# A change to a kernel

A Trainium2 kernel in raw Bass. Each change is traced through the code before it is run; then its result is given, and at the end why.

## The inputs

From the reference program:

~~~python
D_MODEL = 1024
BATCH = 1
SEQ = 256
DEPTH = 2
N_Q_HEADS = 16
N_KV_HEADS = 2
HEAD_DIM = 64
WINDOW = 128
ATT_BLOCK = 128
GLA_HEADS = 4
GLA_DK = 128
GLA_DV = 256
GLA_RANK = 16
GLA_GATE_NORMALIZER = 16.0
GLA_CHUNK = 16
D_FF = 2816
N_MOD = 9
EPS = 1e-6
ATT_Q_W = N_Q_HEADS * HEAD_DIM
ATT_KV_W = N_KV_HEADS * HEAD_DIM
GLA_K_W = GLA_HEADS * GLA_DK
GLA_V_W = GLA_HEADS * GLA_DV
IN_SPLIT_SIZES = (ATT_Q_W, ATT_KV_W, ATT_KV_W, GLA_K_W, GLA_K_W, GLA_V_W, GLA_RANK, GLA_V_W, D_MODEL, D_MODEL)
IN_COLS = ATT_Q_W + 2 * ATT_KV_W + 2 * GLA_K_W + 2 * GLA_V_W + GLA_RANK + 2 * D_MODEL
kernel_name = 'hybrid_swa_gla_macaron_adaln'
_drawn_inputs = setup_inputs
def setup_inputs(seed: int = 0) -> dict:
    key = jax.random.key(seed)
    ks = jax.random.split(key, 20)
    def w(k, shape, fan_in, gain=1.0):
        return jax.random.normal(k, shape, jnp.float32) * (gain * fan_in ** -0.5)
    def norm_gain(k, shape):
        return 1.0 + 0.02 * jax.random.normal(k, shape, jnp.float32)
    L = DEPTH
    return {
        'x': jax.random.normal(ks[0], (BATCH, SEQ, D_MODEL), jnp.float32),
        'c': jax.random.normal(ks[1], (BATCH, D_MODEL), jnp.float32),
        'ada_w': w(ks[2], (L, D_MODEL, N_MOD * D_MODEL), D_MODEL, 0.5),
        'ada_b': 0.02 * jax.random.normal(ks[3], (L, N_MOD * D_MODEL), jnp.float32),
        'norm1': norm_gain(ks[4], (L, D_MODEL)),
        'ffn1_w_in': w(ks[5], (L, D_MODEL, 2 * D_FF), D_MODEL),
        'ffn1_w_out': w(ks[6], (L, D_FF, D_MODEL), D_FF),
        'norm_mix': norm_gain(ks[7], (L, D_MODEL)),
        'mix_w_in': w(ks[8], (L, D_MODEL, IN_COLS), D_MODEL),
        'attn_sinks': jax.random.normal(ks[9], (L, N_Q_HEADS), jnp.float32),
        'gla_w_gate': w(ks[10], (L, GLA_RANK, GLA_K_W), GLA_RANK),
        'gla_b_gate': 0.1 * jax.random.normal(ks[11], (L, GLA_K_W), jnp.float32),
        'gla_out_norm': norm_gain(ks[12], (L, GLA_DV)),
        'mix_w_out': w(ks[13], (L, D_MODEL, D_MODEL), D_MODEL),
        'norm2': norm_gain(ks[14], (L, D_MODEL)),
        'ffn2_w_in': w(ks[15], (L, D_MODEL, 2 * D_FF), D_MODEL),
        'ffn2_w_out': w(ks[16], (L, D_FF, D_MODEL), D_FF),
        'final_norm': norm_gain(ks[17], (D_MODEL,)),
    }
def setup_inputs(seed=0):
    import zlib
    import numpy as np
    out = dict(_drawn_inputs(seed))
    spreads = {}
    factors = {'norm1': 8.0,
     'norm_mix': 8.0,
     'attn_sinks': 64.0,
     'gla_b_gate': 7.801,
     'gla_out_norm': 8.0,
     'norm2': 8.0,
     'final_norm': 8.115}
    for name, (base, spread) in spreads.items():
        noise = np.random.default_rng([zlib.crc32(name.encode()), seed]).standard_normal(out[name].shape)
        drawn = base * np.exp(spread * noise) if base else spread * noise
        out[name] = __import__('jax').numpy.asarray(drawn.astype(out[name].dtype))
    for name, factor in factors.items():
        out[name] = (out[name] * factor).astype(out[name].dtype)
    return out
~~~

## The kernel

This version passes the check below. Parts that the changes do not touch are left out, as marked.

~~~python
from contextlib import ExitStack
import concourse.bass as bass
from concourse import mybir
F32 = mybir.dt.float32
F32R = mybir.dt.float32r
I32 = mybir.dt.int32
ALU = mybir.AluOpType
ACT = mybir.ActivationFunctionType
AX_X = mybir.AxisListType.X
P = 128
L = 2
D = 1024
KD = D // P
SEQ = 256
T = SEQ // P
D_FF = 2816
FC = 256
NJ = D_FF // FC
HEADS, DH, GROUP = 16, 64, 8
GH, DK, DV, RANK = 4, 128, 256, 16
CH = 16
NC = P // CH
EPS = 1e-6
MASKED = -1e30
RSQRT_SEED = float(0x5F3759DF)
UNIT = 2048
KA = 4
QKV0 = RANK + 2 * 128
N_CHUNK = 13
MIX_UNITS = 2 * N_CHUNK + KD // 2
NS = 3
MQ = MIX_UNITS // NS
FFN_UNITS = (NJ, NJ, NJ - 1)
NSEQ = [2 * n + MQ for n in FFN_UNITS]
ADA_W = 3 * D
C_LKV, C_Q, C_VB, C_KB, C_QB, C_R, C_GB, C_GA = 0, 1, 3, 5, 6, 7, 9, 11
TRANSPOSED = (C_KB, C_QB, C_Q, C_Q + 1)
HEAD_ORDER = [0, 1, 2, 3, 8, 9, 10, 11, 4, 5, 6, 7, 12, 13, 14, 15]
ADA_AT = ((0, 0), (2, 2), (4, 5), (7, 8), (10, 11), (13, 14), (16, 17), (19, 20))
def mix_plan():
    steps = {
        2: [("gate_z",)], 3: [("gate_log",)], 11: [("gate_exp",), ("ks_diff", 0)], 12: [("k_turn",), ("ks_mul", 0)],
        13: [("q_exp",), ("state",)], 18: [("lin_rms", 0)],
        22: [("lin_norm", 0), ("lin_rms", 1), ("lin_norm", 1)],
    }
    for r in range(4):
        for at, what in ((14, "a"), (15, "o")):
            steps.setdefault(at + 2 * r, []).append((what, r))
        if r:
            steps.setdefault(12 + 2 * r, []).append(("ks_diff", r))
            steps.setdefault(13 + 2 * r, []).append(("ks_mul", r))
    for i in range(HEADS + 2):
        steps.setdefault(4 + i, []).insert(0, ("head", i))
    steps[4 + HEADS + 2] = [("att_norm",)] + steps.get(4 + HEADS + 2, [])
    plan = []
    for u in range(2 * N_CHUNK):
        plan.append(("unit", u))
        late = u in (11, 13)
        if u % 2 and late:
            plan.append(("evac", u // 2))
        plan += steps.get(u, [])
        if u % 2 and not late:
            plan.append(("evac", u // 2))
        plan.append(("split_lo", u + NS - 1))
        for k, (two, third) in enumerate(ADA_AT):
            plan += [("ada", k, (0, 1))] * (u == two) + [("ada", k, (2,))] * (u == third)
        plan.append(("split_hi", u + NS))
    plan.insert(plan.index(("unit", 2 * N_CHUNK - 1)) + 1, ("merge", 0))
    plan.append(("merge", 1))
    return plan
PLAN = mix_plan()
class Signal:
    def __init__(self, sem, per_layer, before=0, by=1):
        self.sem, self.per_layer, self.before, self.by = sem, per_layer, before, by
    def at(self, layer, n):
        return layer * (self.per_layer * self.by) + (n + self.before) * self.by
class Chain:
    def __init__(self, engine, sem, per_layer):
        self.engine, self.sem, self.per_layer = engine, sem, per_layer
        self.before, self.start, self.n = 0, 0, 0
    def enter(self, layer):
        self.before = self.n
        self.start, self.n = layer * self.per_layer + self.before, 0
    def leave(self):
        assert self.n == self.per_layer, (self.n, self.per_layer)
        self.start, self.n = L * self.per_layer + self.before, 0
    def link(self, ins):
        self.n += 1
        ins.then_inc(self.sem, 1)
        self.engine.wait_ge(self.sem, self.start + self.n)
NEWTON_THREES = (3.0, 12.0, 768.0)
NEWTON_SCALE = 2.0 ** 26
ACT_CHAIN, DVE_CHAIN = 2, 104
def trunk(nc, x_in, cond_in, stream0, stream1, stream2, w_last, ada_first, ada_w, ada_bias, gains, sinks, gate_w, gate_b,
          gla_gain, final_gain, out):
    w_stream = (stream0, stream1, stream2)
    with ExitStack() as ctx:
        def sb(name, shape, dt=F32):
            return ctx.enter_context(nc.sbuf_tensor(name, shape, dt))
        def signal(name, per_layer, before=0, by=1):
            return Signal(ctx.enter_context(nc.semaphore(name)), per_layer, before, by)
        w_raw = [sb(f"w_raw{s}", [P, UNIT]) for s in range(NS)]
        w_hi = [sb(f"w_hi{s}", [P, UNIT], F32R) for s in range(NS)]
        w_lo = [sb(f"w_lo{s}", [P, UNIT], F32R) for s in range(NS)]
        ada_raw = sb("ada_raw", [P, ADA_W])
        ada_acc = sb("ada_acc", [P, 3, D])
        x = sb("x", [P, T, D])
        xn = sb("xn", [P, T, D])
        h_hi = sb("h_hi", [P, KD, SEQ], F32R)
        h_lo = sb("h_lo", [P, KD, SEQ], F32R)
# ... lines 111 to 119 left out
        newton = sb("newton", [P, 2, 2])
        sink_rows = sb("sink_rows", [P, HEADS])
        gate_weight = sb("gate_weight", [RANK, GH * DK])
        gate_bias = sb("gate_bias", [P, GH])
# ... lines 124 to 126 left out
        with ExitStack() as ffn_ctx:
            silu_g = ffn_ctx.enter_context(nc.sbuf_tensor("silu_g", [P, T, FC], F32))
            hidden = ffn_ctx.enter_context(nc.sbuf_tensor("hidden", [P, T, FC], F32))
            hid_hi = ffn_ctx.enter_context(nc.sbuf_tensor("hid_hi", [P, 2, SEQ], F32R))
            hid_lo = ffn_ctx.enter_context(nc.sbuf_tensor("hid_lo", [P, 2, SEQ], F32R))
            last_raw = ffn_ctx.enter_context(nc.sbuf_tensor("last_raw", [P, UNIT], F32))
            last_hi = ffn_ctx.enter_context(nc.sbuf_tensor("last_hi", [P, UNIT], F32R))
            last_lo = ffn_ctx.enter_context(nc.sbuf_tensor("last_lo", [P, UNIT], F32R))
        with ExitStack() as first_ctx:
            ada_stage = [first_ctx.enter_context(nc.sbuf_tensor(f"ada_stage{k}", [P, 2 * D], F32)) for k in range(KD)]
            diag = [first_ctx.enter_context(nc.sbuf_tensor(f"diag{t}", [P, P], F32)) for t in range(T)]
# ... lines 138 to 159 left out
        neg_max = sb("neg_max", [P, HEADS, 2])
        row_sum = sb("row_sum", [P, HEADS, 2])
        sink_exp = sb("sink_exp", [P, HEADS, 2])
        th_buf = z_buf[:, :, :].rearrange("p h s -> p (h s)").rearrange("p (t n) -> p t n", t=T)
        ps = ctx.enter_context(nc.psum_tensor("ps", [P, 8, 512], F32))
        SUMS, HID, Y = 3, 2, 4
        SCORES, TURNED, LIN = 4, 5, 6
# ... lines 167 to 177 left out
        cond_ready = signal("cond_ready", 0)
        hi_done = [signal(f"hi_done{s}", NSEQ[s]) for s in range(NS)]
        last_hi_done = signal("last_hi_done", 2)
        squared = signal("squared", 3 * T)
# ... lines 182 to 186 left out
        act_chain = ctx.enter_context(nc.semaphore("act_chain"))
        log_done = signal("log_done", 1)
        exps_done = signal("exps_done", 3)
        evac_act = signal("evac_act", 6)
        tanh_done = signal("tanh_done", 6)
        k_state_t_done = signal("k_state_t_done", 1)
        state_done = signal("state_done", 1)
        ks_exp = signal("ks_exp", 4)
        lin_out = signal("lin_out", 4)
        lin_squared = signal("lin_squared", 4)
        probs_done = signal("probs_done", HEADS)
        probs_t_done = signal("probs_t_done", HEADS)
        att_out = signal("att_out", HEADS)
        sink_exp_done = signal("sink_exp_done", 1)
        mrg_hi_done = signal("mrg_hi_done", 2)
        lo_done = [signal(f"lo_done{s}", NSEQ[s], before=1) for s in range(NS)]
        last_lo_done = signal("last_lo_done", 2)
        diag_done = signal("diag_done", 3 * T)
        h_mod_dve = signal("h_mod_dve", 3 * T)
        h_ready = signal("h_ready", 3 * T * 2)
        hidden_done = signal("hidden_done", 2 * NJ * T)
        hid_ready = signal("hid_ready", 2 * (NJ + 1))
        x_ready = signal("x_ready", 3 * T, before=T)
        first_cleared = signal("first_cleared", 0)
        stage_used = signal("stage_used", 0)
        ada_used = signal("ada_used", 3 * KD, before=1)
        mods_ready = signal("mods_ready", 3, before=1)
        dve_chain = ctx.enter_context(nc.semaphore("dve_chain"))
        z_done = signal("z_done", 1)
        diffs_done = signal("diffs_done", 2)
        evac_dve = signal("evac_dve", 1)
        k_state_done = signal("k_state_done", 1)
        q_ready = signal("q_ready", 1)
        ks_diff = signal("ks_diff", 4)
        ks_ready = signal("ks_ready", 4)
        a_ready = signal("a_ready", 4)
        th_used = signal("th_used", 6)
        scores_read = signal("scores_read", HEADS)
        soft_ready = signal("soft_ready", HEADS)
        sink_diff = signal("sink_diff", 1)
        merged = signal("merged", 2)
        mrg_ready = signal("mrg_ready", 2)
        final_done = signal("final_done", 0)
        used = [signal(f"used{s}", NSEQ[s], before=1) for s in range(NS)]
        gu0_done = signal("gu0_done", 2 * NJ)
        hid_tr = signal("hid_tr", 2 * (NJ + 1))
        down_t0 = signal("down_t0", 2)
        last_used = signal("last_used", 2)
        y0_done = signal("y0_done", 3)
        x_tr = signal("x_tr", 3 * T * 2)
        gate_sum = signal("gate_sum", 6)
        cols_sum = signal("cols_sum", 3, before=1)
# ... lines 239 to 242 left out
        o_mm = signal("o_mm", 4)
        scores_mm = signal("scores_mm", HEADS)
        turned = signal("turned", HEADS + 1)
        mrg_tr = signal("mrg_tr", 2)
        FFN1, MIX, FFN2 = range(3)
        q0 = {FFN1: [0, 0, 0], MIX: list(FFN_UNITS), FFN2: [n + MQ for n in FFN_UNITS]}
        ffn_no = {FFN1: 0, FFN2: 1}
        MADE = 9
        CONSTS = 4
        def bank_of(c):
            return 2 * (c % 2)
        def flat(ap):
            return ap.rearrange("p a b -> p (a b)")
        def chunk_done(engine, layer, c):
            u = 2 * c + 1
            engine.wait_ge(used[u % NS].sem, used[u % NS].at(layer, q0[MIX][u % NS] + u // NS + 1))
        def half_of(buf, t, half):
            return buf[:, half * KA:(half + 1) * KA, t * P:(t + 1) * P]
        def as_tiles(ap):
            return ap.rearrange("p (k i) -> p k i", i=P)
        block = ctx.enter_context(nc.Block())
        @block.sync
        def _(sp):
            sp.dma_start(cond[:, :], cond_in).then_inc(const_in.sem, 16)
            sp.dma_start(gain_cols[:, :, :], gains).then_inc(const_in.sem, 16)
            sp.dma_start(x[:, :, :], x_in).then_inc(const_in.sem, 16)
            sp.wait_ge(first_cleared.sem, 1)
            sp.dma_start(ada_acc[0:1, 1:3, :], ada_bias[0:1, 1:3, :]).then_inc(const_in.sem, 16)
            for k in range(KD):
                sp.dma_start(ada_stage[k][:, :], ada_first[k]).then_inc(stage_in[k].sem, 16)
            def load(s, layer, q):
                sp.wait_ge(lo_done[s].sem, lo_done[s].at(layer, q))
                sp.dma_start(w_raw[s][:, :], w_stream[s][bass.ds(layer * NSEQ[s] + q, 1)].rearrange("a p n -> p (a n)"))\
                    .then_inc(raw_in[s].sem, 16)
            def load_ada(layer, n):
                sp.wait_ge(ada_used.sem, ada_used.at(layer, n))
                sp.dma_start(ada_raw[:, :], ada_w[bass.ds(layer * (3 * KD) + n, 1)].rearrange("a p n -> p (a n)"))\
                    .then_inc(ada_in.sem, 16)
            def ffn(layer, stage):
                q = q0[stage]
                for s in range(NS):
                    load(s, layer, q[s])
                load(0, layer, q[0] + 1)
# ... lines 286 to 317 left out
            for t in range(T):
                sp.wait_ge(final_done.sem, t + 1)
                sp.dma_start(out[t * P:(t + 1) * P, :], xn[:, t, :]).then_inc(out_sent.sem, 16)
            sp.wait_ge(out_sent.sem, T * 16)
        @block.gpsimd
        def _(pool):
            def seed(n):
                pool.memset(ada_acc[:, :, :], 0.0).then_inc(acc_cleared.sem, 1)
                pool.wait_ge(acc_cleared.sem, n)
                for m in range(3):
                    pool.dma_start(ada_acc[0:1, m, :], ada_bias[n:n + 1, m, :]).then_inc(seeded[m].sem, 16)
# ... lines 329 to 349 left out
        def _(act):
            chain = Chain(act, act_chain, ACT_CHAIN)
            def split_hi(s, layer, q):
                act.wait_ge(raw_in[s].sem, raw_in[s].at(layer, q + 1))
                act.wait_ge(used[s].sem, used[s].at(layer, q))
                act.activation(w_hi[s][:, :], w_raw[s][:, :], ACT.Copy).then_inc(hi_done[s].sem, 1)
            def square(layer, n, t):
                act.wait_ge(x_ready.sem, x_ready.at(layer, (n - 1) * T + t + 1))
                act.activation(xn[:, t, :], x[:, t, :], ACT.Square, accum_out=sum_sq[:, t:t + 1])\
                    .then_inc(squared.sem, 1)
            def prepare(layer, n, t):
                act.wait_ge(x_tr.sem, x_tr.at(layer, (n * T + t) * 2 + 2))
                act.wait_ge(mods_ready.sem, mods_ready.at(layer, n))
                for k in range(KA, KD):
                    last = act.activation(xn[:, t, k * P:(k + 1) * P], ps[:, 2 * t + 1, (k - KA) * P:(k - KA + 1) * P],
                                          ACT.Identity, bias=mod_shift[:, k:k + 1], scale=mod_scale[:, k:k + 1])
                last.then_inc(h_mod_act.sem, 1)
                for half, mod in enumerate((h_mod_dve, h_mod_act)):
                    act.wait_ge(mod.sem, mod.at(layer, n * T + t + 1))
                    act.activation(half_of(h_hi, t, half), as_tiles(xn[:, t, half * 512:(half + 1) * 512]), ACT.Copy)\
                        .then_inc(h_hi_done.sem, 1)
            def gate_half(layer, stage, half):
                act.wait_ge(gate_sum.sem, gate_sum.at(layer, 2 * stage + half + 1))
                act.activation(gate_row[:, half * 512:(half + 1) * 512], ps[:, SUMS, :], ACT.Copy,
                               scale=1.0 if stage == MIX else 0.5).then_inc(gate_row_done.sem, 1)
            def ffn(layer, stage):
                q, f = q0[stage], ffn_no[stage]
                def hid_part(j):
                    act.wait_ge(hid_tr.sem, hid_tr.at(layer, f * (NJ + 1) + j + 1))
                    act.wait_ge(used[2].sem, used[2].at(layer, q[2] + j))
                    act.activation(flat(hid_hi[:, :, :]), ps[:, HID, :], ACT.Copy).then_inc(hid_hi_done.sem, 1)
                def last_hid_part(t):
                    act.wait_ge(hid_tr.sem, hid_tr.at(layer, f * (NJ + 1) + NJ + t))
                    if t == 0:
                        act.wait_ge(down_t0.sem, down_t0.at(layer, f + 1))
                    else:
                        act.wait_ge(used[2].sem, used[2].at(layer, q[2] + NJ - 1))
                    act.activation(hid_hi[:, :, t * P:(t + 1) * P],
                                   ps[:, HID, :].rearrange("p (k i) -> p k i", k=2)[:, :, t * P:(t + 1) * P],
                                   ACT.Copy).then_inc(hid_hi_done.sem, 1)
                def silu(j, t, first=False):
                    if t == 0:
                        act.wait_ge(gu0_done.sem, gu0_done.at(layer, f * NJ + j + 1))
                    else:
                        act.wait_ge(used[1].sem, used[1].at(layer, q[1] + j + 1))
                    if not first:
                        act.wait_ge(hidden_done.sem, hidden_done.at(layer, (f * NJ + j) * T + t + 1 - T))
                    act.activation(silu_g[:, t, :], ps[:, t, 0:FC], ACT.Silu).then_inc(silu_done.sem, 1)
# ... lines 398 to 426 left out
            def mix(layer):
                square(layer, MIX, 1)
                prepare(layer, MIX, 1)
                for what, *arg in PLAN:
# ... lines 431 to 433 left out
                    elif what == "evac":
# ... lines 435 to 438 left out
                        if c == C_LKV:
                            act.activation(lr_t[0:RANK], ps[0:RANK, 0, 0:SEQ], ACT.Copy)
                            act.activation(k_t[:, :], ps[:, 0, SEQ:2 * SEQ], ACT.Copy)
                            act.activation(flat(v_att[:, :, :]), ps[:, 1, 0:SEQ], ACT.Copy).then_inc(evac_act.sem, 1)
                        elif c == C_KB:
                            act.activation(flat(kb_t[:, :, :]), flat(ps[:, b:b + 2, :]), ACT.Copy)\
# ... lines 445 to 477 left out
                    elif what == "state":
                        act.wait_ge(state_mm.sem, state_mm.at(layer, 1))
                        act.activation(state[:, :], flat(ps[:, LIN:LIN + 2, :]), ACT.Copy).then_inc(state_done.sem, 1)
                    elif what == "ks_diff":
                        act.wait_ge(ks_diff.sem, ks_diff.at(layer, arg[0] + 1))
                        for c in range(NC):
                            part = k_scaled[:, :, c, 0:CH * (c + 1)]
# ... lines 485 to 498 left out
                    elif what == "head":
                        i = arg[0]
                        if i < HEADS:
                            p, h = probs[i % 2], HEAD_ORDER[i]
                            act.wait_ge(soft_ready.sem, soft_ready.at(layer, i + 1))
                            act.activation(p[:, 0:2 * P], p[:, 0:2 * P], ACT.Exp, bias=neg_max[:, h, 0:1],
                                           accum_out=row_sum[:, h, 0:1])
                            act.activation(p[:, 2 * P:3 * P], p[:, 2 * P:3 * P], ACT.Exp, bias=neg_max[:, h, 1:2],
                                           accum_out=row_sum[:, h, 1:2]).then_inc(probs_done.sem, 1)
                        if 2 <= i:
                            h = HEAD_ORDER[i - 2]
                            act.wait_ge(turned.sem, turned.at(layer, i))
                            act.activation(xn[:, :, h * DH:(h + 1) * DH],
                                           ps[:, TURNED, 3 * P:4 * P].rearrange("p (t d) -> p t d", t=T),
                                           ACT.Copy).then_inc(att_out.sem, 1)
                        if 1 <= i <= HEADS:
                            act.wait_ge(turned.sem, turned.at(layer, i))
                            act.activation(probs_t[(i - 1) % 2][:, :], ps[:, TURNED, 0:3 * P], ACT.Copy)\
                                .then_inc(probs_t_done.sem, 1)
                    elif what == "att_norm":
                        act.wait_ge(sink_diff.sem, sink_diff.at(layer, 1))
                        act.activation(flat(sink_exp[:, :, :]), flat(sink_exp[:, :, :]), ACT.Exp)\
                            .then_inc(sink_exp_done.sem, 1)
                    elif what == "merge":
                        half = arg[0]
                        act.wait_ge(mrg_tr.sem, mrg_tr.at(layer, half + 1))
                        for t in range(T):
                            last = act.activation(half_of(h_hi, t, half), as_tiles(ps[:, 2 - 2 * half + t, :]), ACT.Copy)
                        last.then_inc(mrg_hi_done.sem, 1)
                split_hi(2, layer, q0[MIX][2] + MQ - 1)
                gate_half(layer, MIX, 0)
                split_hi(0, layer, q0[FFN2][0])
                gate_half(layer, MIX, 1)
                square(layer, FFN2, 0)
                split_hi(1, layer, q0[FFN2][1])
                prepare(layer, FFN2, 0)
            act.wait_ge(const_in.sem, CONSTS * 16)
            act.activation(cond[:, :], cond[:, :], ACT.Silu).then_inc(cond_ready.sem, 1)
            square(0, 0, 0)
            split_hi(0, 0, 0)
            prepare(0, 0, 0)
            split_hi(1, 0, 0)
            with act.Fori(0, L) as layer:
                chain.enter(layer)
                ffn(layer, FFN1)
                mix(layer)
                ffn(layer, FFN2)
            chain.leave()
            square(L, 0, 1)
        @block.vector
        def _(dve):
            chain = Chain(dve, dve_chain, DVE_CHAIN)
            def split_lo(s, layer, q):
                dve.wait_ge(hi_done[s].sem, hi_done[s].at(layer, q + 1))
                dve.tensor_tensor(w_lo[s][:, :], w_raw[s][:, :], w_hi[s][:, :].bitcast(F32), ALU.subtract)\
                    .then_inc(lo_done[s].sem, 1)
            def rsqrt(y, v, tmp, sums, width):
                chain.link(dve.tensor_scalar(v, sums, 1.0 / width, EPS, ALU.mult, ALU.add))
                chain.link(dve.tensor_scalar(y.bitcast(I32), v.bitcast(I32), -0.5, RSQRT_SEED, ALU.mult, ALU.add))
                for n in range(3):
                    chain.link(dve.scalar_tensor_tensor(out=tmp, in0=y, scalar=-0.5, in1=y, op0=ALU.mult, op1=ALU.mult))
                    chain.link(dve.tensor_tensor(tmp, tmp, v, ALU.mult))
                    last = dve.scalar_tensor_tensor(out=y, in0=tmp, scalar=1.5, in1=y, op0=ALU.add, op1=ALU.mult)
                    if n < 2:
                        chain.link(last)
                return last
            def norm(layer, n, t):
                v, y = newton[:, 0, t:t + 1], rstd[:, t:t + 1]
                r = newton[:, 1, t:t + 1]
                dve.wait_ge(squared.sem, squared.at(layer, n * T + t + 1))
                chain.link(dve.tensor_scalar(v, sum_sq[:, t:t + 1], NEWTON_SCALE / D, NEWTON_SCALE * EPS,
                                             ALU.mult, ALU.add))
                chain.link(dve.tensor_scalar(y.bitcast(I32), v.bitcast(I32), -0.5, RSQRT_SEED - 2.0 ** 31,
                                             ALU.mult, ALU.add))
                for three in NEWTON_THREES:
                    chain.link(dve.scalar_tensor_tensor(out=r, in0=y, scalar=y, in1=v, op0=ALU.mult, op1=ALU.mult))
                    chain.link(dve.scalar_tensor_tensor(out=y, in0=r, scalar=three, in1=y, op0=ALU.subtract,
                                                        op1=ALU.mult))
            def norm_diag(layer, n, t):
                norm(layer, n, t)
                dve.tensor_scalar(diag[t][:, :], ident[:, :], rstd[:, t:t + 1], None, ALU.mult)\
                    .then_inc(diag_done.sem, 1)
            def prepare(layer, n, t):
                dve.wait_ge(mods_ready.sem, mods_ready.at(layer, n))
                dve.wait_ge(x_tr.sem, x_tr.at(layer, (n * T + t) * 2 + 1))
                for k in range(KA):
                    last = dve.tensor_scalar(xn[:, t, k * P:(k + 1) * P], ps[:, 2 * t, k * P:(k + 1) * P],
                                             mod_scale[:, k:k + 1], mod_shift[:, k:k + 1], ALU.mult, ALU.add)
                last.then_inc(h_mod_dve.sem, 1)
                for half in range(2):
                    dve.wait_ge(h_hi_done.sem, h_hi_done.at(layer, (n * T + t) * 2 + half + 1))
                    dve.tensor_tensor(half_of(h_lo, t, half), as_tiles(xn[:, t, half * 512:(half + 1) * 512]),
                                      half_of(h_hi, t, half).bitcast(F32), ALU.subtract).then_inc(h_ready.sem, 1)
            def residual(layer, stage, t):
                if t == 0:
                    dve.wait_ge(gate_row_done.sem, gate_row_done.at(layer, 2 * stage + 2))
                    dve.wait_ge(y0_done.sem, y0_done.at(layer, stage + 1))
                elif stage == MIX:
                    dve.wait_ge(used[2].sem, used[2].at(layer, q0[MIX][2] + MQ))
                else:
                    dve.wait_ge(last_used.sem, last_used.at(layer, ffn_no[stage] + 1))
                chain.link(dve.tensor_tensor(xn[:, t, :], flat(ps[:, Y + 2 * t:Y + 2 * t + 2, :]), gate_row[:, :],
                                             ALU.mult))
                dve.tensor_tensor(x[:, t, :], x[:, t, :], xn[:, t, :], ALU.add).then_inc(x_ready.sem, 1)
            def next_stage(layer, stage):
                take_mods(layer, stage, layer * 3 + (stage + 1))
                prepare(layer, stage + 1, 0)
                residual(layer, stage, 1)
            def add_ada(layer, stage, k, vectors=(0, 1, 2)):
                n = stage * KD + k
                dve.wait_ge(ada_in.sem, ada_in.at(layer, n + 1))
                dve.wait_ge(ada_used.sem, ada_used.at(layer, n))
                col = cond[:, k:k + 1] if isinstance(k, int) else cond[:, bass.ds(k, 1)]
                for m in vectors:
                    last = dve.scalar_tensor_tensor(out=ada_acc[:, m, :], in0=ada_raw[:, m * D:(m + 1) * D], scalar=col,
                                                    in1=ada_acc[:, m, :], op0=ALU.mult, op1=ALU.add)
                if 2 in vectors:
                    last.then_inc(ada_used.sem, 1)
            def take_mods(layer, stage, n_gain):
                dve.wait_ge(cols_sum.sem, cols_sum.at(layer, stage + 1))
                dve.tensor_copy(mod_shift[:, :], ps[:, SUMS, 0:KD])
                gain = gain_cols[:, n_gain:n_gain + 1, :] if isinstance(n_gain, int) else gain_cols[:, bass.ds(n_gain, 1), :]
                dve.scalar_tensor_tensor(out=mod_scale[:, :], in0=ps[:, SUMS, KD:2 * KD], scalar=1.0,
                                         in1=flat(gain), op0=ALU.add, op1=ALU.mult).then_inc(mods_ready.sem, 1)
            def ffn(layer, stage):
                q, f = q0[stage], ffn_no[stage]
                def hid_part(j):
                    dve.wait_ge(hid_hi_done.sem, hid_hi_done.at(layer, f * (NJ + 1) + j + 1))
                    dve.tensor_tensor(flat(hid_lo[:, :, :]), ps[:, HID, :], flat(hid_hi[:, :, :]).bitcast(F32),
                                      ALU.subtract).then_inc(hid_ready.sem, 1)
                def last_hid_part(t):
                    dve.wait_ge(hid_hi_done.sem, hid_hi_done.at(layer, f * (NJ + 1) + NJ + t))
                    rows = (slice(None), slice(None), slice(t * P, (t + 1) * P))
                    dve.tensor_tensor(hid_lo[rows], ps[:, HID, :].rearrange("p (k i) -> p k i", k=2)[rows],
                                      hid_hi[rows].bitcast(F32), ALU.subtract).then_inc(hid_ready.sem, 1)
                def gated(j, t):
                    dve.wait_ge(silu_done.sem, silu_done.at(layer, (f * NJ + j) * T + t + 1))
                    dve.tensor_tensor(hidden[:, t, :], silu_g[:, t, :], ps[:, t, FC:2 * FC], ALU.mult)\
                        .then_inc(hidden_done.sem, 1)
                def step(j):
                    hid_part(j - 1)
                    split_lo(0, layer, q[0] + j + 1)
                    for t in range(T):
                        gated(j, t)
                    split_lo(1, layer, q[1] + j + 1)
                    split_lo(2, layer, q[2] + j)
# ... lines 645 to 672 left out
            def mix(layer):
# ... lines 674 to 679 left out
                for what, *arg in PLAN:
# ... lines 681 to 685 left out
                    elif what == "evac":
# ... lines 687 to 696 left out
                        if c < C_GB:
                            dve.scalar_tensor_tensor(out=w_gates[cols], in0=th_buf, scalar=1.0, in1=ps[:, b:b + 2, :],
                                                     op0=ALU.add, op1=ALU.mult).then_inc(th_used.sem, 1)
                        elif c < C_GA:
                            dve.scalar_tensor_tensor(out=w_gates[cols], in0=th_buf, scalar=1.0, in1=w_gates[cols],
                                                     op0=ALU.add, op1=ALU.mult).then_inc(th_used.sem, 1)
                            dve.wait_ge(th_used.sem, th_used.at(layer, n + 1))
                            for t in range(T):
# ... lines 705 to 708 left out
                        else:
                            dve.scalar_tensor_tensor(out=xn[cols], in0=th_buf, scalar=1.0, in1=xn[cols],
                                                     op0=ALU.add, op1=ALU.mult).then_inc(th_used.sem, 1)
                            dve.wait_ge(th_used.sem, th_used.at(layer, n + 1))
                            dve.tensor_tensor(xn[cols], xn[cols], vb[cols], ALU.add).then_inc(merged.sem, 1)
                    elif what == "gate_z":
                        dve.wait_ge(z_mm.sem, z_mm.at(layer, 1))
# ... lines 716 to 779 left out
                    elif what == "lin_rms":
                        t = arg[0]
                        heads = slice(t * GH, (t + 1) * GH)
                        dve.wait_ge(lin_squared.sem, lin_squared.at(layer, 2 * t + 2))
                        chain.link(rsqrt(gla_rstd[:, heads], gla_nt[:, 0, heads], gla_nt[:, 1, heads], gla_ss[:, heads], DV))
                    elif what == "lin_norm":
                        t = arg[0]
                        for h in range(GH):
                            o, w = (b[:, t, h * DV:(h + 1) * DV] for b in (vb, w_gates))
                            last = dve.scalar_tensor_tensor(out=o, in0=o, scalar=gla_rstd[:, t * GH + h:t * GH + h + 1],
                                                            in1=w, op0=ALU.mult, op1=ALU.mult)
                        chain.link(last)
                    elif what == "head" and arg[0] < HEADS:
                        i = arg[0]
                        p, h = probs[i % 2], HEAD_ORDER[i]
                        dve.wait_ge(scores_mm.sem, scores_mm.at(layer, i + 1))
                        if i >= 2:
                            dve.wait_ge(turned.sem, turned.at(layer, i - 1))
                        dve.scalar_tensor_tensor(out=p[:, :], in0=ps[:, SCORES, 0:3 * P], scalar=DH ** -0.5,
                                                 in1=att_mask[:, :], op0=ALU.mult, op1=ALU.add)\
                            .then_inc(scores_read.sem, 1)
                        dve.wait_ge(scores_read.sem, scores_read.at(layer, i + 1))
                        dve.tensor_reduce(row_max[:, 0:1], p[:, 0:2 * P], AX_X, ALU.max)
                        chain.link(dve.tensor_reduce(row_max[:, 1:2], p[:, 2 * P:3 * P], AX_X, ALU.max))
                        dve.tensor_scalar(neg_max[:, h, :], row_max[:, :], sink_rows[:, h:h + 1], -1.0, ALU.max, ALU.mult)\
                            .then_inc(soft_ready.sem, 1)
                    elif what == "att_norm":
                        both = sink_rows[:, :].rearrange("p (h a) -> p h a", a=1).broadcast_to([P, HEADS, 2])
                        dve.wait_ge(soft_ready.sem, soft_ready.at(layer, HEADS))
                        dve.tensor_tensor(sink_exp[:, :, :], neg_max[:, :, :], both, ALU.add).then_inc(sink_diff.sem, 1)
                        dve.wait_ge(sink_exp_done.sem, sink_exp_done.at(layer, 1))
                        chain.link(dve.tensor_tensor(flat(row_sum[:, :, :]), flat(row_sum[:, :, :]),
                                                     flat(sink_exp[:, :, :]), ALU.add))
                        chain.link(dve.reciprocal(flat(sink_exp[:, :, :]), flat(row_sum[:, :, :])))
                        chain.link(dve.tensor_scalar(flat(sink_exp[:, :, :]), flat(sink_exp[:, :, :]), 0.5, None, ALU.mult))
                        dve.wait_ge(att_out.sem, att_out.at(layer, HEADS))
                        for t in range(T):
                            y = xn[:, t, :].rearrange("p (h d) -> p h d", d=DH)
                            inv = sink_exp[:, :, 1 - t:2 - t].broadcast_to([P, HEADS, DH])
                            last = dve.tensor_tensor(y, y, inv, ALU.mult)
                        chain.link(last)
                    elif what == "merge":
                        half = arg[0]
                        dve.wait_ge(mrg_hi_done.sem, mrg_hi_done.at(layer, half + 1))
                        for t in range(T):
                            last = dve.tensor_tensor(half_of(h_lo, t, half), as_tiles(ps[:, 2 - 2 * half + t, :]),
                                                     half_of(h_hi, t, half).bitcast(F32), ALU.subtract)
                        last.then_inc(mrg_ready.sem, 1)
                split_lo(1, layer, q0[MIX][1] + MQ - 1)
                split_lo(2, layer, q0[MIX][2] + MQ - 1)
                split_lo(0, layer, q0[FFN2][0])
                residual(layer, MIX, 0)
                norm_diag(layer, FFN2, 0)
                split_lo(1, layer, q0[FFN2][1])
                next_stage(layer, MIX)
            dve.memset(ada_acc[:, 1:3, :], 0.0).then_inc(first_cleared.sem, 1)
            for s in range(NS):
                dve.nop().then_inc(lo_done[s].sem, 1)
            dve.nop().then_inc(ada_used.sem, 1)
            dve.wait_ge(const_in.sem, CONSTS * 16)
            for t in range(T):
# ... lines 841 to 844 left out
            for k in range(KD):
# ... lines 846 to 848 left out
                for m in (1, 2):
                    last = dve.scalar_tensor_tensor(out=ada_acc[:, m, :], in0=ada_stage[k][:, (m - 1) * D:m * D],
                                                    scalar=cond[:, k:k + 1], in1=ada_acc[:, m, :],
                                                    op0=ALU.mult, op1=ALU.add)
                last.then_inc(stage_used.sem, 1)
            split_lo(0, 0, 0)
            take_mods(0, -1, 0)
            prepare(0, 0, 0)
# ... lines 857 to 870 left out
        def _(pe):
            def product(o, lhs, rhs, start, stop, shared=False):
                for n, (a, b) in enumerate(((0, 0), (1, 0), (0, 1))):
                    last = pe.matmul(o, lhs[a], rhs[b], start=start and n == 0, stop=stop and n == 2,
                                     skip_group_check=shared)
                return last
            def unit_ready(s, layer, q):
                pe.wait_ge(lo_done[s].sem, lo_done[s].at(layer, q + 1))
            def prepare(layer, n, t):
                pe.wait_ge(diag_done.sem, diag_done.at(layer, n * T + t + 1))
                for half in range(2):
                    for k in range(KA):
                        o = (half * KA + k) * P
                        last = pe.matmul(ps[:, 2 * t + half, k * P:(k + 1) * P], x[:, t, o:o + P], diag[t][:, :],
                                         start=True, stop=True)
                    last.then_inc(x_tr.sem, 1)
            def h_is_ready(layer, n, t, half):
                pe.wait_ge(h_ready.sem, h_ready.at(layer, (n * T + t) * 2 + half + 1))
            def h_tile(k, t):
                return [part[:, k, t * P:(t + 1) * P] for part in (h_hi, h_lo)]
            def w_cols(s, a, b):
                return [part[s][:, a:b] for part in (w_hi, w_lo)]
            def down(t, parts, w, k0, start, stop):
                for k in range(2):
                    for n in range(2):
                        o = (2 * k + n) * 512
                        last = product(ps[:, Y + 2 * t + n, :], [a[:, k0 + k, t * P:(t + 1) * P] for a in parts],
                                       [part[:, o:o + 512] for part in w], start=start and k == 0, stop=stop and k == 1)
                return last
            def sum_gate(layer, stage, half):
                if half:
                    pe.wait_ge(gate_row_done.sem, gate_row_done.at(layer, 2 * stage + 1))
                else:
                    pe.wait_ge(ada_used.sem, ada_used.at(layer, (stage + 1) * KD))
                pe.matmul(ps[:, SUMS, :], ones[:, :], ada_acc[:, 0, half * 512:(half + 1) * 512], start=True, stop=True)\
                    .then_inc(gate_sum.sem, 1)
            def sum_cols():
                for m in (1, 2):
                    for k in range(KD):
                        last = pe.matmul(ps[:, SUMS, (m - 1) * KD + k:(m - 1) * KD + k + 1],
                                         ada_acc[:, m, k * P:(k + 1) * P], ones[:, 0:1], start=True, stop=True)
                last.then_inc(cols_sum.sem, 1)
            def ffn(layer, stage):
                q, f = q0[stage], ffn_no[stage]
                def up(j, half, t):
                    for k in range(KA):
                        last = product(ps[:, t, :], h_tile(half * KA + k, t), w_cols(half, k * 512, (k + 1) * 512),
                                       start=half == 0 and k == 0, stop=half == 1 and k == KA - 1)
                    if t == 1:
                        last.then_inc(used[half].sem, 1)
                    elif half == 1:
                        last.then_inc(gu0_done.sem, 1)
                def up0(j):
                    unit_ready(0, layer, q[0] + j)
                    for t in range(T):
                        pe.wait_ge(hidden_done.sem, hidden_done.at(layer, (f * NJ + j) * T + t + 1 - T))
                        up(j, 0, t)
                def up1(j):
                    unit_ready(1, layer, q[1] + j)
                    for t in range(T):
                        up(j, 1, t)
                def turn(j, t):
                    pe.wait_ge(hidden_done.sem, hidden_done.at(layer, (f * NJ + j) * T + t + 1))
                    for k in range(2):
                        last = pe.transpose(ps[:, HID, k * SEQ + t * P:k * SEQ + (t + 1) * P],
                                            hidden[:, t, k * P:(k + 1) * P], ident[:, :])
                    return last
                def turns(j):
                    turn(j, 0)
                    turn(j, 1).then_inc(hid_tr.sem, 1)
                def downs(j, start):
                    pe.wait_ge(hid_ready.sem, hid_ready.at(layer, f * (NJ + 1) + j + 1))
                    unit_ready(2, layer, q[2] + j)
                    for t in range(T):
                        last = down(t, (hid_hi, hid_lo), (w_hi[2], w_lo[2]), 0, start, False)
                    last.then_inc(used[2].sem, 1)
# ... lines 947 to 982 left out
            def evacuated(layer, c):
                if c == C_QB:
                    pe.wait_ge(evac_dve.sem, evac_dve.at(layer, 1))
                elif c < C_R:
                    pe.wait_ge(evac_act.sem, evac_act.at(layer, c + 1))
                elif c < C_GB:
                    pe.wait_ge(th_used.sem, th_used.at(layer, c - C_R + 1))
                else:
                    pe.wait_ge(tanh_done.sem, tanh_done.at(layer, c - C_R + 1))
            def turn_merged(layer, half):
                pe.wait_ge(merged.sem, merged.at(layer, half + 1))
                for t in range(T):
                    for k in range(KA):
                        last = pe.transpose(ps[:, 2 - 2 * half + t, k * P:(k + 1) * P],
                                            xn[:, t, half * 512 + k * P:half * 512 + (k + 1) * P], ident[:, :])
                last.then_inc(mrg_tr.sem, 1)
            def att_v(half, t):
                for k in range(KA):
                    last = product(ps[:, 1, t * P:(t + 1) * P], h_tile(half * KA + k, t),
                                   w_cols(half, k * QKV0 + RANK + P, (k + 1) * QKV0),
                                   start=half == 0 and k == 0 and t == 0, stop=half == 1 and k == KA - 1, shared=True)
                return last
# ... lines 1005 to 1033 left out
            def head(layer, i):
# ... lines 1035 to 1043 left out
                if i >= 2:
# ... lines 1045 to 1047 left out
                    if n >= 1:
                        pe.wait_ge(att_out.sem, att_out.at(layer, n))
                    o = [ps[:, TURNED, 3 * P + t * DH:3 * P + (t + 1) * DH] for t in range(T)]
                    pe.matmul(o[0], p[:, 2 * P:3 * P], v_att[:, 0, v0:v0 + DH], start=True, stop=True)
# ... lines 1052 to 1062 left out
            def mix(layer):
# ... lines 1064 to 1124 left out
                def out_unit(n, tiles):
                    u = 2 * N_CHUNK + n
                    unit_ready(u % NS, layer, q0[MIX][u % NS] + u // NS)
                    for t in tiles:
                        last = down(t, (h_hi, h_lo), (w_hi[u % NS], w_lo[u % NS]), 2 * n, n == 0, n == KD // 2 - 1)
                        if t == 1:
                            last.then_inc(used[u % NS].sem, 1)
                    return last
                pe.wait_ge(mrg_ready.sem, mrg_ready.at(layer, 1))
# ... lines 1134 to 1156 left out
def kernel(**inputs):
# ... lines 1158 to 1161 left out
    def tiles(w):
        return w.reshape(w.shape[0] // P, P, w.shape[1]).transpose(1, 0, 2)
    stream = [np.zeros((L * n + 1, P, UNIT), np.float32) for n in NSEQ]
    last = np.empty((L * 2, P, UNIT), np.float32)
    sizes = (HEADS * DH, 2 * DH, 2 * DH, GH * DK, GH * DK, GH * DV, RANK, GH * DV, D, D)
    at = [0]
# ... lines 1168 to 1173 left out
    for layer in range(L):
# ... lines 1175 to 1212 left out
    def cols(v):
        return v.reshape(-1, P).T
# ... lines 1215 to 1234 left out
    args = [nc.dram_tensor(k, v.shape, mybir.dt.from_np(v.dtype), kind="ExternalInput").ap() for k, v in arrays.items()]
    out = nc.dram_tensor("out", (SEQ, D), F32, kind="ExternalOutput").ap()
# ... lines 1237 to 1240 left out
~~~

## The check

Each version is built for the chip and then run in the instruction-level simulator with its race detector on. The run must end, and the outputs must be finite and agree with the reference within bounds. A version can fail by a data race, a semaphore race, a deadlock, NaN or inf, wrong values, a read of memory that it has not written, or a refusal by the build. The simulator fills memory that was never written with NaN and refuses most reads of bytes that still belong to an earlier tile. The race detector takes semaphore waits and drains, with what follows from them, as order. Queue order serves between TensorE's matmuls and transposes, except in the row-tile case below; on another engine it does not order a compute instruction's write after an earlier compute instruction's read, whatever the distance. It also counts as data races, when nothing orders them, two engines on one PSUM bank and 32-partition quadrant, reads included; two matmuls from different row tiles of one tiling mode into one bank and quadrant; and two Pool instructions in which different Q7 cores both read or both write the same 16 partitions, the cores being counted from each operand's start partition. A wait on an engine's compute instruction covers its earlier compute instructions. Most reads of SBUF or PSUM bytes last written under another tensor's name are refused, padding included.

## Change 1, to the kernel above

~~~diff
--- before.py
+++ after.py
@@ -37,6 +37,7 @@
 TRANSPOSED = (C_KB, C_QB, C_Q, C_Q + 1)
 HEAD_ORDER = [0, 1, 2, 3, 8, 9, 10, 11, 4, 5, 6, 7, 12, 13, 14, 15]
 ADA_AT = ((0, 0), (2, 2), (4, 5), (7, 8), (10, 11), (13, 14), (16, 17), (19, 20))
+SPLIT_FIRST = (3, 20, 21, 22)
 def mix_plan():
     steps = {
         2: [("gate_z",)], 3: [("gate_log",)], 11: [("gate_exp",), ("ks_diff", 0)], 12: [("k_turn",), ("ks_mul", 0)],
@@ -51,20 +52,29 @@
             steps.setdefault(13 + 2 * r, []).append(("ks_mul", r))
     for i in range(HEADS + 2):
         steps.setdefault(4 + i, []).insert(0, ("head", i))
-    steps[4 + HEADS + 2] = [("att_norm",)] + steps.get(4 + HEADS + 2, [])
+    steps.setdefault(15, []).append(("att_norm", 0))
+    steps[22].insert(0, ("att_norm", 1))
+    split_lo = {u: [("split_lo", u + NS - 1)] for u in range(22)}
+    split_lo[22] = [("split_lo", 24), ("split_lo", 25)]
+    split_lo.update({u: [("split_lo", u + NS)] for u in range(23, 26)})
     plan = []
     for u in range(2 * N_CHUNK):
         plan.append(("unit", u))
         late = u in (11, 13)
+        if u in SPLIT_FIRST:
+            plan += split_lo[u]
         if u % 2 and late:
             plan.append(("evac", u // 2))
         plan += steps.get(u, [])
         if u % 2 and not late:
             plan.append(("evac", u // 2))
-        plan.append(("split_lo", u + NS - 1))
+        if u not in SPLIT_FIRST and u < 23:
+            plan += split_lo[u]
         for k, (two, third) in enumerate(ADA_AT):
             plan += [("ada", k, (0, 1))] * (u == two) + [("ada", k, (2,))] * (u == third)
         plan.append(("split_hi", u + NS))
+        if u >= 23:
+            plan += split_lo[u]
     plan.insert(plan.index(("unit", 2 * N_CHUNK - 1)) + 1, ("merge", 0))
     plan.append(("merge", 1))
     return plan
@@ -90,7 +100,7 @@
         self.engine.wait_ge(self.sem, self.start + self.n)
 NEWTON_THREES = (3.0, 12.0, 768.0)
 NEWTON_SCALE = 2.0 ** 26
-ACT_CHAIN, DVE_CHAIN = 2, 104
+ACT_CHAIN, DVE_CHAIN = 2, 108
 def trunk(nc, x_in, cond_in, stream0, stream1, stream2, w_last, ada_first, ada_w, ada_bias, gains, sinks, gate_w, gate_b,
           gla_gain, final_gain, out):
     w_stream = (stream0, stream1, stream2)
@@ -197,7 +207,7 @@
         probs_done = signal("probs_done", HEADS)
         probs_t_done = signal("probs_t_done", HEADS)
         att_out = signal("att_out", HEADS)
-        sink_exp_done = signal("sink_exp_done", 1)
+        sink_exp_done = signal("sink_exp_done", 2)
         mrg_hi_done = signal("mrg_hi_done", 2)
         lo_done = [signal(f"lo_done{s}", NSEQ[s], before=1) for s in range(NS)]
         last_lo_done = signal("last_lo_done", 2)
@@ -223,7 +233,7 @@
         th_used = signal("th_used", 6)
         scores_read = signal("scores_read", HEADS)
         soft_ready = signal("soft_ready", HEADS)
-        sink_diff = signal("sink_diff", 1)
+        sink_diff = signal("sink_diff", 2)
         merged = signal("merged", 2)
         mrg_ready = signal("mrg_ready", 2)
         final_done = signal("final_done", 0)
@@ -258,6 +268,8 @@
             engine.wait_ge(used[u % NS].sem, used[u % NS].at(layer, q0[MIX][u % NS] + u // NS + 1))
         def half_of(buf, t, half):
             return buf[:, half * KA:(half + 1) * KA, t * P:(t + 1) * P]
+        def of_heads(ap, b):
+            return ap.rearrange("p (a b h) t -> p a b (h t)", a=2, b=2)[:, :, b, :]
         def as_tiles(ap):
             return ap.rearrange("p (k i) -> p k i", i=P)
         block = ctx.enter_context(nc.Block())
@@ -516,8 +528,9 @@
                             act.activation(probs_t[(i - 1) % 2][:, :], ps[:, TURNED, 0:3 * P], ACT.Copy)\
                                 .then_inc(probs_t_done.sem, 1)
                     elif what == "att_norm":
-                        act.wait_ge(sink_diff.sem, sink_diff.at(layer, 1))
-                        act.activation(flat(sink_exp[:, :, :]), flat(sink_exp[:, :, :]), ACT.Exp)\
+                        act.wait_ge(sink_diff.sem, sink_diff.at(layer, arg[0] + 1))
+                        part = of_heads(sink_exp[:, :, :], arg[0])
+                        act.activation(part, part, ACT.Exp)\
                             .then_inc(sink_exp_done.sem, 1)
                     elif what == "merge":
                         half = arg[0]
@@ -804,19 +817,22 @@
                         dve.tensor_scalar(neg_max[:, h, :], row_max[:, :], sink_rows[:, h:h + 1], -1.0, ALU.max, ALU.mult)\
                             .then_inc(soft_ready.sem, 1)
                     elif what == "att_norm":
-                        both = sink_rows[:, :].rearrange("p (h a) -> p h a", a=1).broadcast_to([P, HEADS, 2])
-                        dve.wait_ge(soft_ready.sem, soft_ready.at(layer, HEADS))
-                        dve.tensor_tensor(sink_exp[:, :, :], neg_max[:, :, :], both, ALU.add).then_inc(sink_diff.sem, 1)
-                        dve.wait_ge(sink_exp_done.sem, sink_exp_done.at(layer, 1))
-                        chain.link(dve.tensor_tensor(flat(row_sum[:, :, :]), flat(row_sum[:, :, :]),
-                                                     flat(sink_exp[:, :, :]), ALU.add))
-                        chain.link(dve.reciprocal(flat(sink_exp[:, :, :]), flat(row_sum[:, :, :])))
-                        chain.link(dve.tensor_scalar(flat(sink_exp[:, :, :]), flat(sink_exp[:, :, :]), 0.5, None, ALU.mult))
-                        dve.wait_ge(att_out.sem, att_out.at(layer, HEADS))
+                        b = arg[0]
+                        both = sink_rows[:, :].rearrange("p (a b h) -> p a b h", a=2, b=2)[:, :, b, :]
+                        both = both.rearrange("p a (h t) -> p a h t", t=1).broadcast_to([P, 2, 4, 2])
+                        negs = neg_max[:, :, :].rearrange("p (a b h) t -> p a b h t", a=2, b=2)[:, :, b]
+                        diff = sink_exp[:, :, :].rearrange("p (a b h) t -> p a b h t", a=2, b=2)[:, :, b]
+                        part = of_heads(sink_exp[:, :, :], b)
+                        dve.wait_ge(soft_ready.sem, soft_ready.at(layer, (b + 1) * HEADS // 2))
+                        dve.tensor_tensor(diff, negs, both, ALU.add).then_inc(sink_diff.sem, 1)
+                        dve.wait_ge(sink_exp_done.sem, sink_exp_done.at(layer, b + 1))
+                        chain.link(dve.tensor_tensor(part, of_heads(row_sum[:, :, :], b), part, ALU.add))
+                        chain.link(dve.reciprocal(part, part))
+                        chain.link(dve.tensor_scalar(part, part, 0.5, None, ALU.mult))
+                        dve.wait_ge(att_out.sem, att_out.at(layer, (b + 1) * HEADS // 2))
                         for t in range(T):
-                            y = xn[:, t, :].rearrange("p (h d) -> p h d", d=DH)
-                            inv = sink_exp[:, :, 1 - t:2 - t].broadcast_to([P, HEADS, DH])
-                            last = dve.tensor_tensor(y, y, inv, ALU.mult)
+                            y = xn[:, t, :].rearrange("p (a b h d) -> p a b h d", a=2, b=2, d=DH)[:, :, b]
+                            last = dve.tensor_tensor(y, y, diff[:, :, :, 1 - t:2 - t].broadcast_to([P, 2, 4, DH]), ALU.mult)
                         chain.link(last)
                     elif what == "merge":
                         half = arg[0]
@@ -825,7 +841,6 @@
                             last = dve.tensor_tensor(half_of(h_lo, t, half), as_tiles(ps[:, 2 - 2 * half + t, :]),
                                                      half_of(h_hi, t, half).bitcast(F32), ALU.subtract)
                         last.then_inc(mrg_ready.sem, 1)
-                split_lo(1, layer, q0[MIX][1] + MQ - 1)
                 split_lo(2, layer, q0[MIX][2] + MQ - 1)
                 split_lo(0, layer, q0[FFN2][0])
                 residual(layer, MIX, 0)
~~~

### Trace

1. Hunks in order.
 - `SPLIT_FIRST = (3, 20, 21, 22)` is added.
 - `mix_plan` splits att_norm into `("att_norm", 0)` at step 15 and `("att_norm", 1)` at the head of step 22. The split_lo entries become a dict: u to u+2 below 22, 22 to 24 and 25, and u to u+3 from 23.
 - `DVE_CHAIN` goes from 104 to 108.
 - `sink_exp_done` and `sink_diff` go to 2 per layer.
 - The `of_heads` view is added.
 - ACT att_norm works on half of `sink_exp`.
 - DVE att_norm works on halves of `neg_max`, `sink_rows`, `sink_exp`, `row_sum` and `xn`.
 - The DVE tail loses `split_lo(1, layer, q0[MIX][1] + MQ - 1)`.

2. Which heads does a half name? With `(a b h)`, a=2, b=2, h=4, b=0 gives heads 0-3 and 8-11, and b=1 gives 4-7 and 12-15. `HEAD_ORDER` places exactly 0-3, 8-11 in its first eight entries. So `soft_ready` 8 and `att_out` 8 cover b=0, and 16 covers b=1. The selection is right.

3. Step 15 contents. The r loop gives `("o", 0)` and then `("ks_mul", 1)`. Head 11 is inserted in front, and att_norm 0 is appended last. On DVE, `soft_ready` 8 came at head 7, step 11. On ACT, `att_out` is incremented at head i≥2, so increment 8 is issued at head 9, step 13. Both precede step 15. ACT reaches att_norm 0 after head 11, which needs `soft_ready` 12 from DVE head 11 earlier in the same step, so no cycle shows in the printed lines. The bodies of "o" and part of PE's head are left out.

4. Data of half 0. ACT may still be writing `xn` for heads 4 onward while DVE scales b=0. Those are columns 256-511 and 768-1023, against 0-255 and 512-767: disjoint. `row_sum` of b=0 is written by ACT's `accum_out`. DVE reads it after `sink_exp_done.at(layer, 1)`, whose ACT instruction follows those exps, and a wait covers the engine's earlier ones. `sink_exp` passes DVE to ACT through `sink_diff` and back through `sink_exp_done`. The multiplies read `diff` after the chain link on the 0.5 scaling. The race suspicion closes on these waits.

5. Operand shapes. `part` is [P, 2, 8], with free steps 16 and 1. `negs`, `diff` and `both` are [P, 2, 4, 2]. The last multiply is [P, 2, 4, 64], a partition dim and three free dims, with a repeated source only. Everything lies in SBUF as fp32, and partitions come from dim 0 alone, as the Trainium skill's SBUF page requires. In-place reciprocal and tensor_scalar use identical input and output patterns, so the partial-overlap hazard does not arise.

6. Chain count. The old att_norm linked four times (add, reciprocal, scale, last multiply). The new one links four times per half, eight in all: 104 + 4 = 108, which agrees. `sink_diff` and `sink_exp_done` each rise by two per layer, matching `per_layer` 2.

7. Which units does split_lo cover? u=0..21 gives 2..23, u=22 gives 24 and 25, and u=23, 24, 25 give 26, 27, 28. The removed tail line was stream 1, index MQ-1 = 9, that is unit 28. The remaining tail line is stream 2, index 9, unit 29. Each unit appears once, in order per stream, so `lo_done` counts are unchanged.

8. split_hi coverage, for the same units. The plan appends `("split_hi", u + NS)` for u=0..25, units 3..28. The ACT tail `split_hi(2, layer, q0[MIX][2] + MQ - 1)` is unit 29. So the high half of unit 25 is made by the entry at the end of step 22, and of unit 24 at the end of step 21. The dispatch lines in both mix bodies are left out, but the tail calls and totals fix this mapping.

9. Early splits at 3, 20 and 21. Step 3 begins with split_lo 5, whose high part is ACT's entry at the end of step 2. Step 20 takes unit 22 from the end of step 19, and step 21 takes unit 23 from the end of step 20. In each case DVE waits for ACT to finish the previous step, whose DVE work is already issued ahead. No cycle appears here.

10. Early splits at 22. Is unit 25's high part available that soon? The plan for step 22 reads: unit 22, split_lo 24, split_lo 25, att_norm 1, lin_norm 0, lin_rms 1, lin_norm 1, then split_hi 25. DVE's `split_lo` for 25 (stream 1, index 8) begins with `dve.wait_ge(hi_done[s].sem, hi_done[s].at(layer, q + 1))`. With q0[MIX][1] = 11, q = 19. In layer 0 the wait is for `hi_done1` = 20, while ACT's earlier entries through unit 22 (index 7) leave it at 19.

11. Can ACT reach that increment? ACT walks the same `PLAN`. Before split_hi 25 it meets att_norm 1: `act.wait_ge(sink_diff.sem, sink_diff.at(layer, arg[0] + 1))`, value 2 in layer 0. The only increment of `sink_diff` is on DVE's `dve.tensor_tensor(diff, negs, both, ALU.add).then_inc(sink_diff.sem, 1)`. Half 0 left it at 1, and the second one sits behind DVE's blocked split_lo 25. DVE waits for `hi_done1` 20 from ACT, and ACT waits for `sink_diff` 2 from DVE. Each waits in its own instruction stream, so neither can pass the other.

12. Does another source break the cycle? `hi_done1` rises only in ACT's `split_hi(1, ...)`. The next one in ACT order is unit 25's, after the blocked wait. The old plan put att_norm before DVE's split_lo at step 22, and that split was unit 24, already made at step 21. The late entries at 23..25 are appended after split_hi in the same step, so they do not share the trouble. Only unit 25 at step 22 does.

13. Weighing. The regrouped arithmetic, views and counts hold. The cycle at step 22 of layer 0 depends on no timing: split_lo 25 precedes att_norm 1 on DVE, while att_norm 1 precedes split_hi 25 on ACT. No data race, semaphore race or wrong value is found ahead of it. The forecast is that the run stops in the first layer's mix with Vector and Scalar waiting on each other, and TensorE then starved of unit 25.

Verdict before the run: it deadlocks (chance of passing: 3 in 100).

### Result

The version deadlocked.

~~~text
DeadlockException: Deadlock detected!
simulate(): machine quiescent with 44 timeline(s) still parked — deadlock:
  core 0 I-1328: parked on SemWait { wait: SyncWait { sync_type: semaphore, id: 174, ant_name: Some("sink_diff"), wait_mode: sem_ge_reg, wait_value: None, wait_reg: Some("Activation_tmp_935") }, receive_overhead_ns: 8 }
  core 0 I-2626: parked on SemWait { wait: SyncWait { sync_type: semaphore, id: 124, ant_name: Some("hi_done1"), wait_mode: sem_ge_reg, wait_value: None, wait_reg: Some("DVE_tmp_2621") }, receive_overhead_ns: 7 }
  core 0 I-456: parked on SemWait { wait: SyncWait { sync_type: semaphore, id: 149, ant_name: Some("lo_done1"), wait_mode: sem_ge_reg, wait_value: None, wait_reg: Some("SP_tmp_447") }, receive_overhead_ns: 0 }
  core 0 I-4950: parked on SemWait { wait: SyncWait { sync_type: semaphore, id: 149, ant_name: Some("lo_done1"), wait_mode: sem_ge_reg, wait_value: None, wait_reg: Some("PE_tmp_4921") }, receive_overhead_ns: 29 }
[cut]
~~~

## Trying a fix

Step 11 of the trace found this cycle. `I-1328` is Scalar parked on `sink_diff` before att_norm 1, and `I-2626` is Vector parked on `hi_done1` in split_lo 25, whose split_hi Scalar has not reached. SP and TensorE, parked on `lo_done1`, wait behind Vector.

~~~diff
--- before.py
+++ after.py
@@ -55,7 +55,5 @@
     steps.setdefault(15, []).append(("att_norm", 0))
     steps[22].insert(0, ("att_norm", 1))
-    split_lo = {u: [("split_lo", u + NS - 1)] for u in range(22)}
-    split_lo[22] = [("split_lo", 24), ("split_lo", 25)]
-    split_lo.update({u: [("split_lo", u + NS)] for u in range(23, 26)})
+    split_lo = {u: [("split_lo", u + NS - 1)] for u in range(23)}
     plan = []
     for u in range(2 * N_CHUNK):
@@ -74,6 +72,6 @@
             plan += [("ada", k, (0, 1))] * (u == two) + [("ada", k, (2,))] * (u == third)
         plan.append(("split_hi", u + NS))
-        if u >= 23:
-            plan += split_lo[u]
+        if u >= 22:
+            plan.append(("split_lo", u + NS))
     plan.insert(plan.index(("unit", 2 * N_CHUNK - 1)) + 1, ("merge", 0))
     plan.append(("merge", 1))
~~~

Vector now reaches att_norm 1 after split_lo 24, whose high half is made at the end of step 21. Scalar then gets `sink_diff` and runs split_hi 25 before split_lo 25 in plan order. Units 2 to 28 still appear once each and in order, so the `lo_done` counts and `DVE_CHAIN` 108 stand. The remaining risk is a fault beyond the deadlock in the left-out mix bodies or the new strided views; it looks small. Chance of passing: 86 in 100.

The patched version passed the check.

The run confirms that the cycle is gone and that the counts and strided views pass; the patched version was not run on a chip. The patch cures the fault by plan order alone, with no added wait. It gives up placing split_lo 25 ahead of att_norm 1 and keeps that place for unit 24. Taking 22 out of `SPLIT_FIRST` would also break the cycle, but would move both splits behind att_norm 1.

## Why change 1 failed

The deciding rule is in the code: a wait at the head of an engine's stream must be met by an instruction that the other engine can reach without anything queued behind that wait. Here neither wait can be met by anything except the other stream's later instruction.

Before the change, each plan `split_lo` took unit u + 2, whose high half, from step 1 on, ended the step before, so that split waited for nothing that lay later in Scalar's plan. A chip would hang too (not run); the Trainium skill's page on debugging hangs lists unsatisfiable semaphore waits as a cause.

The trace in hindsight. The forecast was right. Steps 10 and 11 decided it, and both hold: the wait for `hi_done1` 20 against a count of 19, and the wait for `sink_diff` 2 against a count of 1.

Steps 3 and 8 leaned on left-out lines: the bodies of "o" and of TensorE's `head`, and the dispatch of the splits. The patched version keeps the half-0 `att_norm` at step 15, the regrouped views, the 108 links and the early splits at 3, 20 and 21, and at 22 that of unit 24. Those doubts are therefore settled for the simulator.

To carry over. When a plan walked by several engines has one kind of entry moved earlier, list for each moved entry the wait it begins with. Then check that the other engine's matching increment does not come after a wait that needs, directly or through a third engine, something this engine issues only behind the moved entry.
